# A change to a kernel

A Trainium2 kernel in raw Bass. Each change is traced through the code before it is run; then its result is given, and at the end why.

## The inputs

From the reference program:

~~~python
D_MODEL = 2048
BATCH = 1
SEQ = 256
DEPTH = 2
D_MIX = D_MODEL
GROUP = D_MIX // 4
MLA_HEADS = 4
MLA_NOPE = 128
MLA_ROPE = 64
MLA_V = GROUP // MLA_HEADS
MLA_QK = MLA_NOPE + MLA_ROPE
Q_LORA = 512
KV_LORA = 256
ROPE_BASE = 10000.0
ATT_BLOCK = 128
SC_WIDTH = GROUP
SC_K = 3
CF_WIDTH = GROUP
CF_K = 31
RET_HEADS = 4
RET_DV = GROUP // RET_HEADS
RET_DK = RET_DV // 2
RET_CHUNK = 128
D_FF = 5632
FFN_K = 3
PLE_DIM = 256
EPS = 1e-6
IN_SIZES = (Q_LORA, KV_LORA, MLA_ROPE,
            SC_WIDTH, SC_WIDTH, SC_WIDTH,
            CF_WIDTH, CF_WIDTH,
            RET_HEADS * RET_DK, RET_HEADS * RET_DK,
            RET_HEADS * RET_DV, RET_HEADS * RET_DV)
N_IN = sum(IN_SIZES)
F32 = jnp.float32
D_MIX_2 = D_MODEL
N_GROUPS = 4
GROUP_W = D_MIX_2 // N_GROUPS
HEAD_DIM = 128
N_HEADS = GROUP_W // HEAD_DIM
DIFF_QK_DIM = HEAD_DIM // 2
MOBA_BLOCK = 256
MOBA_TOPK = 3
MOBA_Q_CHUNK = 64
GLA_DK = HEAD_DIM // 2
GLA_DV = HEAD_DIM
GLA_RANK = 16
GLA_TAU = 16.0
Q_BLOCK = 128
def setup_inputs(seed=0):
    out = dict(first_inputs(seed))
    for name, value in second_inputs(seed + 1).items():
        if name != "x":
            out[name + "_2"] = value
    return out
def setup_inputs(seed=0):
    import zlib
    import numpy as np
    out = dict(_drawn_inputs(seed))
    spreads = {}
    factors = {'g_qa': 8.0,
     'g_kva': 8.0,
     'g_qn': 8.0,
     'g_kn': 8.0,
     'g_cf_ln': 5.729,
     'b_cf_ln': 6.252,
     'g_ret': 6.941,
     'g_ffn': 2.857,
     'g_pe': 8.0,
     'norm_g_2': 4.63,
     'fox_fb_2': 64.0,
     'diff_lam_2': 6.033,
     'diff_norm_g_2': 8.0,
     'gla_ba_2': 5.877,
     'gla_norm_g_2': 8.0,
     'final_norm_g_2': 7.635}
    for name, (base, spread) in spreads.items():
        noise = np.random.default_rng([zlib.crc32(name.encode()), seed]).standard_normal(out[name].shape)
        drawn = base * np.exp(spread * noise) if base else spread * noise
        out[name] = jnp.asarray(drawn.astype(out[name].dtype))
    for name, factor in factors.items():
        out[name] = (out[name] * factor).astype(out[name].dtype)
    return out
~~~

## The kernel

This version passes the check below. Parts that the changes do not touch are left out, as marked.

~~~python
from contextlib import ExitStack
import numpy as np
import concourse.bass as bass
from concourse import mybir
F32 = mybir.dt.float32
F32R = mybir.dt.float32r
I32 = mybir.dt.int32
ALU = mybir.AluOpType
ACT = mybir.ActivationFunctionType
AX = mybir.AxisListType.X
P = 128
T = 256
GROUP = 512
D = 2048
DC = D // P
L = 2
# ... lines 17 to 24 left out
RAW = 4
# ... lines 26 to 34 left out
    for base in range(0, P, group):
# ... lines 36 to 43 left out
    for base in range(0, P, group):
# ... lines 45 to 119 left out
    def add(key, name, l, kt, m, count, cols, k0=0):
# ... lines 121 to 152 left out
    return key[0] in ("zq", "zkr", "cfg", "cfa", "wo", "up", "down", "pg", "wout", "gla", "misc", "fox", "diff", "moba", "gates")
# ... lines 154 to 160 left out
def slabs_of(w, kt, m, cols, k0):
    if cols == [None]:
        w, cols = misc_columns(w), [0]
    if isinstance(cols[0], list):
        w, cols = np.concatenate([w[:, c:c + n] for c, n in cols[0]], 1), [0]
    rows = w[k0 * P:(k0 + kt) * P].reshape(kt, P, -1)
    return np.stack([rows[:, :, c:c + m].transpose(1, 0, 2).reshape(P, kt * m) for c in cols])
class Run:
    def __init__(self, slabs, kt, m, count, src, loop, first):
        self.slabs, self.kt, self.m, self.count, self.src, self.loop = slabs, kt, m, count, src, loop
        self.first = first
# ... lines 172 to 176 left out
def _build(nc, d, out, ctx):
    def sb(name, shape, dt=F32):
        return ctx.enter_context(nc.sbuf_tensor(name, shape, dt))
    x = sb("x", [P, DC, T])
    H = sb("H", [P, DC, 2 * T], F32R)
    area_raw = nc.sbuf_tensor("raw", [P, RAW, 2048], F32)
    raw = area_raw.__enter__()
    area_raw.__exit__(None, None, None)
    wlo = sb("wlo", [P, RAW, 2048], F32R)
    whi = sb("whi", [P, RAW, 2048], F32R)
# ... lines 187 to 192 left out
    g_qk = sb("g_qk", [P, L])
    trig = sb("trig", [P, 4, T])
    neglam = sb("neglam", [P, L])
    lamv = sb("lamv", [P, 8])
    wa2 = trig[0:16, 0:L, :]
    pT_hl = sb("pT_hl", [P, L, 2, 2 * T], F32R)
# ... lines 199 to 219 left out
    area_cq = nc.sbuf_tensor("cq", [P, 6, 2 * T], F32R)
    cq = area_cq.__enter__()
    area_cq.__exit__(None, None, None)
    area.__exit__(None, None, None)
    G = ctx.enter_context(nc.sbuf_tensor("G", [P, 2, GC, 2 * T], F32R))
    ctx.enter_context(nc.sbuf_tensor("rest_of_y", [P, 48 * T - 2 * GC * 2 * T], F32))
    bank = [ctx.enter_context(nc.psum_tensor(f"bank{b}", [P, 512], F32)) for b in range(4)]
    pS = ctx.enter_context(nc.psum_tensor("pS", [P, 512], F32))
    pT = ctx.enter_context(nc.psum_tensor("pT", [P, 512], F32))
    pO = ctx.enter_context(nc.psum_tensor("pO", [P, 512], F32))
    pX = ctx.enter_context(nc.psum_tensor("pX", [P, 512], F32))
    aux = [pS, pT, pO, pX]
    sems = {}
    def S(name):
        if name not in sems:
            sems[name] = ctx.enter_context(nc.semaphore(name))
        return sems[name]
    def C(name, a=0, b=None):
        at, w = CONST_AT[name]
        return cst[:, at + a:at + (w if b is None else b)]
# ... lines 240 to 243 left out
    HANDED = ("wo", "pg", "wout", "rg", "gates")
    runs, by, h_free = [], {}, {}
    sources = {"qn": cq, "qr": cq, "kv": cq[:, 4:6, :]}
    for key, _, _, kt, m, count, _, _ in slab_table():
        src = sources.get(key[0], H)
        if key[0] == "down":
            src = G[:, key[2] % 2]
        elif key[0] == "pe":
# ... lines 252 to 258 stand in the diff
        if key[0] in HANDED:
            h_free[key] = 3 * len(h_free)
        runs.append(by[key])
    def run_of(n):
        for r in runs:
            if r.first <= n < r.first + r.count:
                return r
        return None
    def groups(eng, r, tail):
        full = (r.count - max(tail, r.tail)) // 4 if r.loop else 0
# ... lines 269 to 276 left out
        for k in range(4 * full, r.count):
            yield k // 4, k % 4
    def at_run(r, i, j, ahead=0):
        return run_of(r.first + 4 * i + j + ahead) if isinstance(i, int) else r
    Y_ORDER = [list(range(DC)),
               [0, 1, 2, 3, 4, 5, 6, 7, 8, 9, 12, 13, 14, 15, 10, 11]]
    FIRST = (("zq", 0), ("zkr", 6), ("cfg", 7), ("cfa", 11), ("kv", 15), ("qn", 16), ("qr", 17), ("ret", 18),
             ("sc", 26), ("rg", 38))
    STAGES = [key for key, _ in FIRST]
    product = y[:, 12:12 + TAP_RING, :]
    MIXED = (("gla", 0), ("misc", 8), ("fox", 9), ("diff", 21), ("moba", 33), ("gates", 45))
    CHUNK = {"gla": 0, "fox": 8, "diff": 20, "moba": 0, "gates": 12}
# ... lines 289 to 291 left out
    fox_at = slice(32, 32 + 2 * HEADS)
    fox_f, fox_ln, fox_cum = sqacc[fox_at, :], sqtmp[fox_at, :], rstd[fox_at, :]
    fox_keys = z[fox_at, 0:HEADS, :]
    SWAP_8 = list(range(8, 16)) + list(range(8)) + list(range(16, 32))
    SWAP_16 = list(range(16, 32)) + list(range(16))
    def following(l):
        return ("g_mix", 1) if l == 0 else ("norm_g_2", 0)
    def advance(beside, stages=2):
        for _ in range(stages if beside is not None else 0):
            next(beside, None)
    def finish(beside):
        for _ in beside:
# ... lines 304 to 306 left out
    def _(sp):
# ... lines 308 to 311 left out
        for r in runs:
            for i, j in groups(sp, r, 0):
                n = r.first + j
                slot = n % RAW
                if not (isinstance(i, int) and n + 4 * i < RAW):
                    sp.wait_ge(S("slab_done"), n + 4 * i - RAW + 1)
                if isinstance(i, int) and n + 4 * i == 0:
                    continue
                src = r.slabs[bass.ds(4 * i + j, 1)].rearrange("a p w -> p (a w)")
                sp.dma_start(raw[:, slot, 0:r.kt * r.m], src).then_inc(S(f"raw{slot}"), 16)
# ... lines 322 to 327 left out
    def _(pool):
# ... lines 329 to 335 left out
        def square_sum(final, chunks=DC):
# ... lines 337 to 342 left out
            for c in range(chunks):
# ... lines 344 to 349 left out
                if c:
                    pool.wait_ge(S("pool_sq"), done["sq"])
                    ins = pool.tensor_tensor(sqacc[:], sqacc[:], sqtmp[:], ALU.add)
                    if c < chunks - 1:
# ... lines 354 to 359 left out
        def activations(l, g):
            r = by["up", l, g]
            base = (l * NG + g) * GC
            pool.wait_ge(S("square_sum"), done["norm"])
            for i, j in groups(pool, r, 2):
                if j % 2 == 0:
                    continue
# ... lines 367 to 373 left out
                pool.tensor_tensor(gg[:, T:2 * T], act_f[:], gg[:, 0:T].bitcast(F32),
                                   ALU.subtract).then_inc(S("g_ready"), 1)
        for l in range(L):
# ... lines 377 to 388 left out
            square_sum(slab_of(("wo", l)))
# ... lines 390 to 394 left out
        for l in range(L):
# ... lines 396 to 414 left out
    @block.tensor
    def _(pe):
        cnt = {}
# ... lines 418 to 426 stand in the diff
                    pe.wait_ge(S("evac"), n + 4 * i - 3)
                if free is not None:
                    free(j)
                b = bank[n % 4]
                for at in range(r.kt):
                    k = at if order is None else order[at]
                    if at == r.kt * 6 // 8:
                        advance(beside, 1)
                    if base is not None and at == r.kt // 2:
                        (within_first if key[0] in STAGES else within_slab)(key[1], base + 4 * i + j)
                    if operand is not None and j == 0 and (i == 0 if isinstance(i, int) else r.loop):
                        operand(k)
                    w = slice(k * r.m, (k + 1) * r.m)
                    if streams_both(key):
                        pe.matmul(b[0:r.m, :], whi[:, n % RAW, w], r.src[:, k, :], start=at == 0, stop=False)
                    else:
                        pe.matmul(b[0:r.m, 0:T], whi[:, n % RAW, w], r.src[:, k, 0:T], start=at == 0, stop=False)
                        pe.matmul(b[0:r.m, 0:T], whi[:, n % RAW, w], r.src[:, k, T:2 * T], start=False, stop=False)
                    last = pe.matmul(b[0:r.m, 0:T], wlo[:, n % RAW, w], r.src[:, k, 0:T], start=False,
                                     stop=at == r.kt - 1)
                    if key[0] in HANDED and isinstance(i, int) and 4 * i + j == r.count - 1 and at in (3, 7, 11):
                        last.then_inc(S("h_free"), 1)
                last.then_inc(S("slab_done"), 1)
                advance(beside, 1)
                if base is not None:
                    (behind_first if key[0] in STAGES else after_slab)(key[1], base + 4 * i + j)
        def both_units(l):
            r = by["pe", l]
            for u in range(2):
                n = r.first + u
# ... lines 457 to 464 stand in the diff
                            w = slice(8 * P * k + P * (2 * p + o), 8 * P * k + P * (2 * p + o + 1))
                            pe.matmul(dst, whi[:, n % RAW, w], r.src[:, k, 0:T], start=k == 0, stop=False,
                                      skip_group_check=True)
                            pe.matmul(dst, whi[:, n % RAW, w], r.src[:, k, T:2 * T], start=False, stop=False,
                                      skip_group_check=True)
                            last = pe.matmul(dst, wlo[:, n % RAW, w], r.src[:, k, 0:T], start=False, stop=k == 1,
                                             skip_group_check=True)
                    last.then_inc(S("slab_done" if p == 3 else "pe_out"), 1)
        def norm_sum():
            k = nth("norm")
            if k == 1:
                pe.wait_ge(S("x_squares"), 3)
# ... lines 477 to 482 left out
        def norm_beside(late=0):
            for _ in range(1 + late):
                yield
            norm_sum()
            yield
        def gate_norm(l):
            yield
            pe.wait_ge(S("evac"), by["pe", l].first + 2)
            norm_sum()
            yield
        def h_ready(base):
            return lambda c: pe.wait_ge(S("h_ready"), base + c + 1)
        def y_ready(base, block_):
            return lambda c: pe.wait_ge(S("h_ready"), base + Y_ORDER[block_].index(c) + 1)
        def pair_unit(key, banks, free):
# ... lines 498 to 500 left out
            pe.wait_ge(S("lo_ready"), n + 1)
            for p in range(outs // 2):
                pe.wait_ge(*free[p])
                b = bank[banks[p]]
                for o in range(2):
                    dst = b[:, o * T:(o + 1) * T]
                    for k in range(r.kt):
                        w = slice(r.m * k + P * (2 * p + o), r.m * k + P * (2 * p + o + 1))
                        pe.matmul(dst, whi[:, n % RAW, w], r.src[:, k, 0:T], start=k == 0, stop=False,
                                  skip_group_check=True)
                        pe.matmul(dst, whi[:, n % RAW, w], r.src[:, k, T:2 * T], start=False, stop=False,
                                  skip_group_check=True)
                        last = pe.matmul(dst, wlo[:, n % RAW, w], r.src[:, k, 0:T], start=False, stop=k == r.kt - 1,
                                         skip_group_check=True)
                last.then_inc(S("slab_done" if 2 * p + 2 == outs else "unit_out"), 1)
        def lora_sums(l):
            pe.wait_ge(S("lora_sq"), l + 1)
            for first, count, src in ((0, 4, w4[:, 0:4, :]), (2, 2, z[:, 12:14, :])):
                for t in range(2):
                    for c in range(count):
                        last = pe.matmul(pX[:, first + t:first + t + 1], src[:, c, t * P:(t + 1) * P], ones[:, 0:1],
                                         start=c == 0, stop=c == count - 1, skip_group_check=True)
            last.then_inc(S("lora_sums"), 1)
        def spread(places):
            pe.wait_ge(S("inverted"), nth("spread"))
            for dst, c in places:
                last = pe.matmul(dst, inv_rms[:, c:c + 1].to_broadcast([P, P]), C("ident"),
                                 start=True, stop=True, skip_group_check=True)
            last.then_inc(S("spread"), 1)
        def key_sums(l):
            pe.wait_ge(S("key_sq"), l + 1)
            for t in range(2):
                tok = slice(t * P, (t + 1) * P)
                pe.matmul(pX[:, 4 * t:4 * t + 4], z[0:64, 6, tok], ones[0:64, 0:4], start=True, stop=False,
                          skip_group_check=True)
                for h in range(HEADS):
                    last = pe.matmul(pX[:, 4 * t + h:4 * t + h + 1], w4[:, h, tok], ones[:, 0:1], start=False,
                                     stop=True, skip_group_check=True)
            last.then_inc(S("key_sums"), 1)
        def query_sums(l):
            pe.wait_ge(S("query_sq"), 2 * (l + 1))
            for t in range(2):
                tok = slice(t * P, (t + 1) * P)
                for p in range(2):
                    pe.matmul(pT[:, 4 * t + 2 * p:4 * t + 2 * p + 2], rstd[:, p * T + t * P:p * T + (t + 1) * P],
                              C("halves"), start=True, stop=False, skip_group_check=True)
                    for h in (2 * p, 2 * p + 1):
                        last = pe.matmul(pT[:, 4 * t + h:4 * t + h + 1], w4[:, h, tok], ones[:, 0:1], start=False,
                                         stop=True, skip_group_check=True)
            last.then_inc(S("query_sums"), 1)
        def turn_halves(lhs, srcs, to):
            for o, src in enumerate(srcs):
                last = pe.matmul(to[:, o * T:(o + 1) * T], lhs, src, start=True, stop=True, skip_group_check=True)
# ... lines 554 to 567 left out
        def ret_scores(l, h):
# ... lines 569 to 574 left out
            pe.matmul(pT[:, T:384], rk[:, P:T], rq[:, P:T], start=False, stop=True,
                      skip_group_check=True).then_inc(S("ret_scores"), 1)
# ... lines 577 to 622 left out
        def gla_levels(l, c, i):
# ... lines 624 to 631 left out
            for v in (2 * i, 2 * i + 1, 8)[0:3 if i == 3 else 2]:
                half = (LEVELS + (0,))[v]
                for e in range(2):
# ... lines 635 to 638 left out
                    if half >= 32:
                        for s in range(0, T, 2 * half):
                            kk, row = s // P, s % P
                            c0 = s + half if kk == 0 else T + s + half - P
                            last = pe.matmul(coarse[row:row + half, c0:c0 + half], ke[:, s:s + half],
                                             qe[:, s + half:s + 2 * half], start=False, stop=True,
                                             skip_group_check=True)
# ... lines 646 to 653 left out
        def gla_weighted(l, c):
            pe.wait_ge(S("gla_soft"), 2 * (2 * l + c + 1))
            pe.wait_ge(S("gla_mid"), 2 * l + c + 1)
            for e in range(2):
# ... lines 658 to 661 left out
                last = pe.matmul(right[:, 384:512], v[:, P:T], p[:, T:384], start=False, stop=True,
                                 skip_group_check=True)
# ... lines 664 to 684 left out
        def behind_first(l, s):
# ... lines 686 to 757 left out
        def after_slab(l, s):
            if s == 8:
                pe.wait_ge(S("evac"), by["gla", l].first + 8)
# ... lines 761 to 784 left out
            if 30 <= s < 38:
                h, u = (s - 30) // 2, s % 2
                pe.wait_ge(S("rope_pair"), 8 * l + (2 if h < 2 else 4))
                half = slice(64 * u, 64 * u + 64)
# ... lines 789 to 808 left out
            if 45 <= s < 49:
                h = s - 45
                scores([(z[:, h, :], z[:, 4 + h, :])], (S("rope_pair"), 8 * l + 8))
# ... lines 812 to 818 stand in the diff
            pe.wait_ge(S("cq_ready"), l + 1)
            pair_unit(("kv", l), [(n + p) % 4 for p in range(4)], [(S("evac"), n - 3 + p) for p in range(4)])
            pair_unit(("qn", l), [n % 4, (n + 1) % 4], [(S("unit_taken"), 4 * l + 1 + p) for p in range(2)])
            behind_first(l, 16)
            pair_unit(("qr", l), [(n + 2) % 4], [(S("unit_taken"), 4 * l + 3)])
            behind_first(l, 17)
            run(("ret", l), None, None, 18, free=lambda j, l=l, n=n: pe.wait_ge(
                *((S("unit_taken"), 4 * l + 4) if j else (S("evac"), n + 1))))
# ... lines 827 to 846 stand in the diff
            run(("wout", l), y_ready(hbase, 1), order=Y_ORDER[1])
            hbase += DC
        pe.wait_ge(S("square_sum"), nth("norm") - 1)
        for t in range(2):
            pe.matmul((pS, pT)[t][:, 0:1], sqacc[:, t * P:(t + 1) * P], ones[:, 0:1], start=True, stop=False,
                      skip_group_check=True)
        pe.wait_ge(S("last_square"), 1)
        for t in range(2):
            last = pe.matmul((pS, pT)[t][:, 0:1], w4[:, 0, t * P:(t + 1) * P], ones[:, 0:1], start=False, stop=True,
                             skip_group_check=True)
        last.then_inc(S("last_sums"), 1)
        pe.wait_ge(S("last_inverse"), 1)
        for t in range(2):
            last = pe.matmul(pX[:, t * P:(t + 1) * P], inv_rms[:, t:t + 1].to_broadcast([P, P]), C("ident"),
                             start=True, stop=True, skip_group_check=True)
        last.then_inc(S("last_spread"), 1)
    @block.scalar
    def _(act):
# ... lines 865 to 872 left out
        def split_hi(r, i, j, ahead):
            rr = at_run(r, i, j, ahead)
            if rr is None:
                return
            n = r.first + j + ahead
            if ahead and isinstance(i, int) and n + 4 * i == AHEAD:
                return
            w = rr.kt * rr.m
            act.wait_ge(S(f"raw{n % RAW}"), 16 * (n // RAW + 1 + i))
            act.activation(whi[:, n % RAW, 0:w], raw[:, n % RAW, 0:w], ACT.Copy).then_inc(S("hi_ready"), 1)
        def run(key, beside=None, base=None, last=None):
            r = by[key]
            for i, j in groups(act, r, AHEAD):
                if not (isinstance(i, int) and r.first + j + 4 * i == 0):
                    act.wait_ge(S("slab_done"), r.first + j + 4 * i)
                handing = last is not None and isinstance(i, int) and 4 * i + j == r.count - 1
                if handing:
                    last(0, 12)
                    yield i, j
                    last(12, DC)
                split_hi(r, i, j, AHEAD)
                if handing:
                    continue
                if base is not None:
                    (beside_first if key[0] in STAGES else beside_slab)(key[1], base + 4 * i + j)
                yield i, j
                advance(beside)
            act.wait_ge(S("slab_done"), r.first + r.count)
        def root(dst, src, mean):
            act.activation(dst, src, ACT.Sqrt, scale=mean, bias=eps[:]).then_inc(S("root"), 1)
# ... lines 903 to 905 left out
        def h_hi(src, name, base):
            for c in range(DC):
                if name:
                    act.wait_ge(S(name), base + c + 1)
                act.activation(H[:, c, 0:T], src(c), ACT.Copy).then_inc(S("h_hi"), 1)
        def x_hi(g, l, name, base, lo=0, hi=DC, handed=None):
            for c in range(lo, hi):
                if handed is not None:
                    r = by[handed]
                    act.wait_ge(*((S("h_free"), h_free[handed] + c // 4 + 1) if c < (10 if handed[0] == "wout" else 12)
                                  else (S("slab_done"), r.first + r.count)))
                act.wait_ge(*((S(f"x_in{c // 4}"), 16) if name == "x_in" else (S(name), base + c + 1)))
                act.activation(H[:, c, 0:T], x[:, c, :], ACT.Copy, scale=col(g, l, c)).then_inc(S("h_hi"), 1)
# ... lines 919 to 926 left out
        def take_values(chunk, frm):
            act.wait_ge(S("values_turned"), nth("values"))
            act.activation(z[:, chunk:chunk + 2, :].rearrange("p a t -> p (a t)"), frm[:], ACT.Copy).then_inc(S("values"), 1)
        def take_head_probs():
            act.wait_ge(S("probs_turned"), nth("take"))
            act.wait_ge(S("head_pv"), nth("v") - 1)
            act.activation(probT[:], pT[:, 0:384], ACT.Copy).then_inc(S("probT"), 1)
        def take_o(dst):
            act.wait_ge(S("head_pv"), cnt["v"])
            act.activation(dst, pO[:, 0:T], ACT.Copy).then_inc(S("o_taken"), 1)
        def squares(dst, src, name, wait):
            act.wait_ge(*wait)
            act.activation(dst, src, ACT.Square).then_inc(S(name), 1)
        def beside_first(l, s):
# ... lines 941 to 944 left out
            if s == 5:
                squares(w4[:], z[:, 0:4, :], "lora_part", (S("evac"), by["zq", l].first + 6))
# ... lines 947 to 957 left out
            if s == 8:
                act.wait_ge(S("lora_f32"), l + 1)
                act.activation(cq[:, :, 0:T], z[:, 0:6, :], ACT.Copy).then_inc(S("cq_hi"), 1)
# ... lines 961 to 992 left out
            if s == 37:
                squares(z[:, 16:20, :], z[:, 24:28, :], "cf_sq", (S("cf_centred"), 4 * (l + 1)))
            if s == 38:
# ... lines 996 to 1001 stand in the diff
                                   bias=col("b_cf_ln", l, c)).then_inc(S("cf_y"), 1)
            if 38 <= s:
                act.wait_ge(S("evac"), by["rg", l].first + s - 37)
                act.activation(z[:, 12 + s - 38, :], z[:, 12 + s - 38, :], ACT.Silu).then_inc(S("silu"), 1)
            if s == 40:
                act.wait_ge(S("evac"), by["sc", l].first + 12)
                act.wait_ge(S("cf_y"), 4 * (l + 1))
                for c in range(12):
                    act.wait_ge(S("h_free"), h_free["rg", l] + c // 4 + 1)
                    act.activation(H[:, c, 0:T], y[:, c, :], ACT.Copy).then_inc(S("h_hi"), 1)
            if s == 41:
                for c in range(12, 16):
                    act.wait_ge(S("ret_gated"), 4 * l + c - 11)
                    act.wait_ge(S("slab_done"), by["rg", l].first + 4)
                    act.activation(H[:, c, 0:T], y[:, c, :], ACT.Copy).then_inc(S("h_hi"), 1)
            if 13 <= s < 29:
                advance(tapping[-1], 4 if s < 28 else 100)
        def tap_products(l):
            for c in POOL_CF:
# ... lines 1021 to 1025 left out
                for s in range(1, 31):
# ... lines 1027 to 1029 left out
                    act.activation(product[:, n % TAP_RING, s:T], u[:, 0:T - s], ACT.Copy,
                                   scale=col("w_cf", l, (30 - s) * 4 + c)).then_inc(S("cf_product"), 1)
                    yield
        def set_up():
            act.wait_ge(S("angles"), 4)
            act.activation(trig[:], trig[:], ACT.Sin).then_inc(S("trig"), 1)
# ... lines 1036 to 1042 stand in the diff
            act.wait_ge(S("slab_done"), r.first)
            act.wait_ge(S("evac"), r.first)
            for p in range(pairs):
                act.wait_ge(S("unit_out"), 4 * key[1] + (p if key[0] == "kv" else 3) + 1)
                b = bank[(by["kv", key[1]].first + p) % 4]
                act.activation(z[:, chunk + 2 * p:chunk + 2 * p + 2, :].rearrange("p a t -> p (a t)"), b[:],
                               ACT.Copy).then_inc(S("unit_taken"), 1)
# ... lines 1050 to 1062 left out
        def gla_mid(pair):
# ... lines 1064 to 1066 left out
            for e in range(2):
                last = act.activation(soft[:, e, P:T], (pS, pT)[e][:, P:T], ACT.Copy, scale=0.125)
            last.then_inc(S("gla_mid"), 1)
        def gla_take(l, c):
            act.wait_ge(S("gla_pv"), 2 * l + c + 1)
            for e in range(2):
                left, right = ((pS, pT), (pX, pO))[e]
                act.activation(y[:, 12 + 2 * c + e, 0:P], left[:, 384:512], ACT.Copy)
                last = act.activation(y[:, 12 + 2 * c + e, P:T], right[:, 384:512], ACT.Copy)
# ... lines 1076 to 1082 left out
        def silu(l, first, count, done):
            act.wait_ge(S("evac"), by["gates", l].first + done)
            act.activation(z[:, first:first + count, :], z[:, first:first + count, :],
# ... lines 1086 to 1136 left out
        def y_split(l, k):
            act.wait_ge(S("y_gated"), 16 * l + (k + 5 if k < 10 else k - 9 if k < 14 else k + 1))
            c = Y_ORDER[1][k]
            act.activation(H[:, c, 0:T], y[:, c, :], ACT.Copy).then_inc(S("h_hi"), 1)
        def scaled_outputs(lo, hi):
            for c in range(lo, hi):
                act.wait_ge(S("evac"), by["wout", L - 1].first + c + 1)
                if c == DC - 1:
                    act.activation(w4[:, 0, :], x[:, c, :], ACT.Square).then_inc(S("last_square"), 1)
                act.activation(z[:, c, :], x[:, c, :], ACT.Copy,
                               scale=col("final_norm_g_2", 0, c)).then_inc(S("scaled_x"), 1)
        act.dma_start(cols[:], d["cols"]).then_inc(S("cols_in"), 16)
        r0 = runs[0]
        split_hi(r0, 0, 0, 0)
        act.wait_ge(S("cols_in"), 16)
        x_hi("g_mix", 0, "x_in", 0)
        act.dma_start(cst[:], d["const"]).then_inc(S("const_in"), 16)
# ... lines 1154 to 1166 stand in the diff
                    unit(("kv", l), 3, 8)
                if key == "qn":
                    unit(("qn", l), 1, 0)
                for _ in run((key, l), None, base):
                    pass
            for _ in run(("wo", l), last=lambda lo, hi, l=l: x_hi("g_ffn", l, "evac", by["wo", l].first, lo, hi, ("wo", l))):
                pass
            for g in range(NG + 1):
                if g < NG:
                    base = (l * NG + g) * GC
                    for i, j in run(("up", l, g)):
                        pair = base + 2 * i + j // 2
                        if g == 0 and isinstance(i, int) and i == 0 and j == 0:
                            norm()
                        if j % 2 == 0:
                            act.wait_ge(S("evac"), by["up", l, g].first + 4 * i + j + 1)
                            act.activation(tmp[:, 2, :], tmp[:, 1, :], ACT.Silu).then_inc(S("gate_silu"), 1)
                        else:
                            act.wait_ge(S("act_f32"), 1 + pair + 1)
                            act.activation(G[:, g % 2, bass.ds(2 * i + j // 2, 1), 0:T].rearrange("p a t -> p (a t)"),
                                           act_f[:], ACT.Copy).then_inc(S("g_hi"), 1)
                if g:
                    def handing(lo, hi, l=l):
                        x_hi("g_pe", l, "evac", by["down", l, NG - 1].first, lo, hi)
                    for _ in run(("down", l, g - 1), last=handing if g == NG else None):
                        pass
# ... lines 1193 to 1199 stand in the diff
                if isinstance(i, int) and i == 0 and j == 0:
                    norm()
                act.wait_ge(S("evac"), by["pg", l].first + 4 * i + j + 1)
                act.activation(tmp[:, 1, :], tmp[:, 0, :], ACT.Sigmoid).then_inc(S("pe_gate"), 1)
            norm()
        act.wait_ge(S("probT"), 8 * L)
# ... lines 1206 to 1208 left out
        for l in range(L):
            for key, base in MIXED:
                for _ in run((key, l), None, base):
# ... lines 1212 to 1214 left out
            handing = scaled_outputs
            if l == 0:
                def handing(lo, hi):
                    x_hi("norm_g_2", 1, "evac", by["wout", 0].first, lo, hi, ("wout", 0))
            for _ in run(("wout", l), last=handing):
# ... lines 1220 to 1227 left out
    def _(dve):
# ... lines 1229 to 1236 left out
        def split_lo(r, i, j, ahead):
            rr = at_run(r, i, j, ahead)
            if rr is None:
                return
            n = r.first + j + ahead
            if ahead and isinstance(i, int) and n + 4 * i == AHEAD:
                return
            w = rr.kt * rr.m
            dve.wait_ge(S("hi_ready"), n + 4 * i + 1)
            dve.tensor_tensor(wlo[:, n % RAW, 0:w], raw[:, n % RAW, 0:w], whi[:, n % RAW, 0:w].bitcast(F32),
                              ALU.subtract).then_inc(S("lo_ready"), 1)
# ... lines 1248 to 1260 stand in the diff
                if base is not None:
                    (after_first if key[0] in STAGES else after_split)(key[1], base + 4 * i + j)
                advance(beside)
        def folded(dst, b, m=P):
            return dve.tensor_reduce(dst, b[0:m, :].rearrange("p (h t) -> p t h", h=2), AX, ALU.add)
        def to_z(key, chunk, m=P, scaled=True, beside=None, base=None, taps=None):
            for i, j, b in run(key, beside, base):
                advance(taps, 0 if 4 * i + j == 0 else 2)
# ... lines 1269 to 1271 left out
                    dve.tensor_tensor(o, o, rms[0:m, :], ALU.mult).then_inc(S("evac"), 1)
                elif scaled:
                    dve.tensor_tensor(o, b[0:m, 0:T], rms[0:m, :], ALU.mult).then_inc(S("evac"), 1)
                else:
                    dve.tensor_copy(o, b[0:m, 0:T]).then_inc(S("evac"), 1)
# ... lines 1277 to 1285 left out
        def x_lo(g, l, lo=0, hi=DC):
            h0 = DC * ((cnt["h"] if lo else nth("h")) - 1)
            for c in range(lo, hi):
                dve.wait_ge(S("h_hi"), h0 + c + 1)
                dve.scalar_tensor_tensor(H[:, c, T:2 * T], x[:, c, :], col(g, l, c), H[:, c, 0:T].bitcast(F32),
                                         ALU.mult, ALU.subtract).then_inc(S("h_ready"), 1)
        def scaled(dst, b, m=P):
            return dve.tensor_tensor(dst, b[0:m, 0:T], rms[0:m, :], ALU.mult)
        def y_lo(block_, lo, hi):
            for k in range(lo, hi):
                c = Y_ORDER[block_][k]
                dve.wait_ge(S("h_hi"), DC * cnt["h"] + k + 1)
                dve.tensor_tensor(H[:, c, T:2 * T], y[:, c, :], H[:, c, 0:T].bitcast(F32),
                                  ALU.subtract).then_inc(S("h_ready"), 1)
        def residual(key, last=None):
            for i, j, b in run(key, last=last):
                xc = x[:, bass.ds(4 * i + j, 1), :].rearrange("p a t -> p (a t)")
                link_in_loop(dve.tensor_tensor(xc, xc, b[:, 0:T], ALU.add), i, j)
                dve.tensor_tensor(xc, xc, b[:, T:2 * T], ALU.add).then_inc(S("evac"), 1)
# ... lines 1305 to 1309 left out
        def loops_end(r, per=1):
            cnt["looplink"] = cnt.get("looplink", 0) + r.count * per
# ... lines 1312 to 1319 left out
        def probs(lam=None, unit=0):
            if lam is None:
# ... lines 1322 to 1368 left out
        def lora_low(l):
            dve.wait_ge(S("cq_hi"), l + 1)
            dve.tensor_tensor(cq[:, :, T:2 * T], z[:, 0:6, :], cq[:, :, 0:T].bitcast(F32),
                              ALU.subtract).then_inc(S("cq_ready"), 1)
# ... lines 1373 to 1376 left out
        def key_rope(l):
            dve.wait_ge(S("rotated"), nth("rot"))
            dve.wait_ge(S("trig"), 1)
            dve.scalar_tensor_tensor(small2[:], small[:], col("g_kn", l, 1), trig[:, 0, :], ALU.mult, ALU.mult)
            link(dve.tensor_tensor(tmp[:, 1, :], pO[:, 0:T], trig[:, 1, :], ALU.mult))
            link(dve.tensor_tensor(small2[:], small2[:], tmp[:, 1, :], ALU.add), "key_rope")
        def keys_scaled(l):
            dve.wait_ge(S("spread"), nth("spread"))
            dve.wait_ge(S("g_qk"), l + 1)
            for p, px in enumerate((pX, pO)):
# ... lines 1387 to 1389 left out
                for e in range(2):
                    half = slice(64 * e, 64 * e + 64)
                    ins = dve.tensor_tensor(z[half, 6 + p, :], small2[half, :], px[half, e * T:(e + 1) * T], ALU.mult)
            ins.then_inc(S("keys_scaled"), 1)
        def query_turned(l):
# ... lines 1395 to 1397 left out
            cos, sin = (trig[:, a, :].rearrange("p (a t) -> p a t", a=1).to_broadcast([P, 2, T]) for a in range(2))
# ... lines 1399 to 1427 left out
            dve.tensor_tensor(y[:, 12 + h, :], y[:, 12 + h, :], z[:, 12 + h, :], ALU.mult).then_inc(S("ret_gated"), 1)
        def after_first(l, s):
            if l == 0 and 2 <= s < 12:
# ... lines 1431 to 1439 stand in the diff
            if s == 7:
                lora_scaled(l)
            if s == 8:
# ... lines 1443 to 1455 left out
            if s in (23, 24):
                first = 16 + 2 * (s - 23)
                rope_two(z[:, first:first + 2, :], trig[:, 2, :], trig[:, 3, :], pX)
# ... lines 1459 to 1484 left out
        def decay_logs(l):
            dve.wait_ge(S("fox_ln"), l + 1)
            dve.wait_ge(S("decay_ln"), l + 1)
            dve.scalar_tensor_tensor(fox_f, fox_f, 0.0, fox_ln, ALU.min, ALU.subtract).then_inc(S("fox_log"), 1)
            for c in range(2):
                link(dve.scalar_tensor_tensor(tmp[:, c, :], tmp[:, c, :], 0.0, w4[:, c, :], ALU.min, ALU.subtract))
# ... lines 1491 to 1508 left out
        def level_diffs(c, i, n):
            if n:
                dve.wait_ge(S("level_ready"), n)
            for u in range(2):
# ... lines 1513 to 1515 left out
                ins = dve.tensor_tensor(decays[:, u, :].rearrange("p (n w) -> p n w", w=2 * half), cum, ref, ALU.subtract)
# ... lines 1517 to 1552 left out
        def gated(l, first, gate, count, scale=1.0):
# ... lines 1554 to 1617 left out
        def setup():
# ... lines 1619 to 1626 left out
            for g in range(2):
                link(dve.tensor_scalar(tmp[:, 2, :], z[:, 23, :], inv[:, g:g + 1], None, ALU.mult))
                for s, shift in ((0, 0.25), (1, 0.0)):
                    a, nn, r = tmp[:, 2, :], tmp[:, 3, :], trig[:, 2 * g + s, :]
                    link(dve.tensor_scalar(nn, a, 1.0 / (2 * PI), shift, ALU.mult, ALU.add))
                    link(dve.tensor_scalar(nn, nn, magic, None, ALU.add))
                    link(dve.tensor_scalar(nn, nn, magic, None, ALU.subtract))
# ... lines 1634 to 1641 left out
            for l in range(L):
# ... lines 1643 to 1645 left out
            yield
        def setup_end():
            dve.wait_ge(S("lam_exp"), 1)
            for l in range(L):
                li = 0.8 - 0.6 * float(np.exp(-0.3 * l))
                link(dve.tensor_scalar(neglam[:, l:l + 1], lamv[:, 5 + 2 * l:6 + 2 * l], lamv[:, 4 + 2 * l:5 + 2 * l],
                                       -li, ALU.subtract, ALU.add))
# ... lines 1653 to 1661 stand in the diff
        dve.wait_ge(S("cols_in"), 16)
        x_lo("g_mix", 0)
        split_lo(r0, 0, 1, 0)
        split_lo(r0, 0, 2, 0)
        for a, b, n in ((0, 4, 2), (8, 12, 4), (0, 8, 0)):
            dve.wait_ge(*((S("x_square"), n) if n else (S("x_squares"), 2)))
            dve.tensor_tensor(y[:, a:a + 4, :], y[:, a:a + 4, :], y[:, b:b + 4, :], ALU.add).then_inc(S("x_squares"), 1)
        split_lo(r0, 0, 3, 0)
        inverse()
        for l in range(L):
            for key, base in FIRST[:2]:
                if key == "zq":
                    to_z((key, l), 0, base=base)
                else:
                    for i, j, b in run((key, l), None, base):
                        link(folded(small[:], b))
                        dve.tensor_tensor(small[:], small[:], rms[:], ALU.mult).then_inc(S("evac"), 1)
            to_z(("cfg", l), 8, base=7)
            taps = cf_taps(l)
            for i, j, b in run(("cfa", l), None, 11):
                c = 4 * i + j
                dve.wait_ge(S("cf_gate"), 4 * l + c + 1)
                link(folded(z[:, 28 + c, :], b))
# ... lines 1685 to 1691 stand in the diff
                    dve.tensor_copy(z[:, chunk:chunk + 2, :].rearrange("p a t -> p (a t)"),
                                    bank[at % 4][:]).then_inc(S("evac"), 1)
                    advance(taps, 3)
            to_z(("ret", l), 16, base=18, taps=taps)
            for i, j, b in run(("sc", l), None, 26):
# ... lines 1697 to 1703 stand in the diff
                    c = k - 8
                    link(scaled(tmp[:, 3, :], b))
                    u, o = z[:, 8 + c, :], tmp[:, 2, :]
                    link(dve.tensor_tensor(u, u, tmp[:, 3, :], ALU.mult))
# ... lines 1708 to 1711 left out
                    dve.tensor_tensor(y[:, 4 + c, :], y[:, 4 + c, :], o, ALU.mult).then_inc(S("evac"), 1)
            to_z(("rg", l), 12, base=38)
            nth("h")
            residual(("wo", l), lambda lo, hi, l=l: x_lo("g_ffn", l, lo, hi))
            for g in range(NG + 1):
                if g < NG:
                    base = (l * NG + g) * GC
                    wc = col_at["w_ffn_conv", l] + g * GC
                    for i, j, b in run(("up", l, g)):
# ... lines 1721 to 1726 left out
                        dve.wait_ge(S("evac"), by["up", l, g].first + 4 * i + j)
                        if g == 0 and isinstance(i, int) and i == 0 and j == 0:
# ... lines 1729 to 1735 left out
                                                 ALU.mult, ALU.add).then_inc(S("evac"), 1)
                    loops_end(by["up", l, g], 4)
                if g:
# ... lines 1739 to 1745 stand in the diff
                k = 4 * i + j
                if isinstance(i, int) and i == 0 and j == 0:
                    inverse()
                link_in_loop(folded(tmp[:, 0, :], b), i, j, 2, 0)
                dve.tensor_tensor(tmp[:, 0, :], tmp[:, 0, :], rms[:], ALU.mult).then_inc(S("evac"), 1)
# ... lines 1751 to 1755 left out
            loops_end(by["pg", l], 2)
            inverse()
        for l in range(L):
            for key, base in MIXED:
                if key == "misc":
                    for i, j, b in run((key, l), None, base):
                        link(folded(small[0:64, :], b, 64))
                        dve.tensor_tensor(small[0:64, :], small[0:64, :], rms[0:64, :], ALU.mult).then_inc(S("evac"), 1)
# ... lines 1764 to 1777 left out
def kernel(**inputs):
# ... lines 1779 to 1782 left out
    slabs = {slab_name(key): slabs_of(inputs[name][l], kt, m, cols, k0)
             for key, name, l, kt, m, count, cols, k0 in slab_table()}
    laid = {"const": np.concatenate(list(CONST.values()), 1), "tables": TABLES, "cols": packed_vectors(inputs),
            "x": inputs["x"][0].reshape(T, DC, P).transpose(2, 1, 0).reshape(P, DC * T),
            "p": inputs["p"][:, 0].reshape(L, T, 2, P).transpose(3, 0, 2, 1).reshape(P, L * 2 * T),
# ... lines 1788 to 1796 left out
~~~

## The check

Each version is built for the chip and then run in the instruction-level simulator with its race detector on. The run must end, and the outputs must be finite and agree with the reference within bounds. A version can fail by a data race, a semaphore race, a deadlock, NaN or inf, wrong values, a read of memory that it has not written, or a refusal by the build. The simulator fills memory that was never written with NaN and refuses most reads of bytes that still belong to an earlier tile.

## Change 1, to the kernel above

~~~diff
--- before.py
+++ after.py
@@ -252,7 +252,7 @@
             src = pT_hl[:, key[1]]
         loop = key[0] in ("wo", "up", "down", "pg", "wout")
         by[key] = Run(d[slab_name(key)], kt, m, count, src, loop, sum(r.count for r in runs))
-        if key[0] == "pg" or key[0] == "up" and key[2] == 0:
+        if key[0] in ("pg", "wo") or key[0] == "up" and key[2] == 0:
             by[key].head = 1
         if key[0] in HANDED[:3] or key[0] == "down" and key[2] == NG - 1:
             by[key].tail = 4
@@ -418,9 +418,44 @@
         def nth(name):
             cnt[name] = cnt.get(name, 0) + 1
             return cnt[name]
-        def run(key, operand=None, beside=None, base=None, free=None, order=None):
+        def high_first(key, h_base, order):
             r = by[key]
+            rank = list(range(r.kt)) if order is None else [order.index(c) for c in range(r.kt)]
+            chunks = list(range(r.kt)) if order is None else order
+            for u in range(2):
+                n = r.first + u
+                pe.wait_ge(S("lo_ready"), n + 1)
+                if n >= 4:
+                    pe.wait_ge(S("evac"), n - 3)
+                b = bank[n % 4]
+                for k in chunks:
+                    if u == 0:
+                        pe.wait_ge(S("h_hi"), h_base + rank[k] + 1)
+                    w = slice(k * r.m, (k + 1) * r.m)
+                    pe.matmul(b[:, 0:T], whi[:, n % RAW, w], r.src[:, k, 0:T], start=k == chunks[0], stop=False,
+                              skip_group_check=True)
+                    pe.matmul(b[:, 0:T], wlo[:, n % RAW, w], r.src[:, k, 0:T], start=False, stop=k == chunks[-1],
+                              skip_group_check=True)
+            for u in range(2):
+                n = r.first + u
+                b = bank[n % 4]
+                for k in chunks:
+                    if u == 0:
+                        pe.wait_ge(S("h_ready"), h_base + rank[k] + 1)
+                    last = pe.matmul(b[:, T:2 * T], whi[:, n % RAW, k * r.m:(k + 1) * r.m], r.src[:, k, T:2 * T],
+                                     start=k == chunks[0], stop=k == chunks[-1], skip_group_check=True)
+                last.then_inc(S("slab_done"), 1)
+        def run(key, operand=None, beside=None, base=None, free=None, order=None, high=None):
+            r = by[key]
+            if high is not None:
+                high_first(key, high, order)
+                advance(beside, 4)
+                if base is not None:
+                    for u in range(2):
+                        (behind_first if key[0] in STAGES else after_slab)(key[1], base + u)
             for i, j in groups(pe, r, 0):
+                if high is not None and isinstance(i, int) and 4 * i + j < 2:
+                    continue
                 n = r.first + j
                 pe.wait_ge(S("lo_ready"), n + 4 * i + 1)
                 if not (isinstance(i, int) and n + 4 * i < 4):
@@ -457,8 +492,8 @@
                 pe.wait_ge(S("lo_ready"), n + 1)
                 for p in range(4):
                     if u == 0:
-                        pe.wait_ge(S("evac"), r.first - 1 + min(p, 1))
-                    b = aux[p] if u else bank[(r.first + 2 + p) % 4]
+                        pe.wait_ge(S("evac"), r.first - 3 + p)
+                    b = aux[p] if u else bank[(r.first + p) % 4]
                     for o in range(2):
                         dst = b[:, o * T:(o + 1) * T]
                         for k in range(2):
@@ -812,7 +847,7 @@
         pe.wait_ge(S("pool_const"), 4)
         hbase = 0
         for l in range(L):
-            run(("zq", l), h_ready(hbase), None, 0)
+            run(("zq", l), h_ready(hbase), None, 0, high=hbase if l else None)
             for key, base in FIRST[1:4]:
                 run((key, l), None, None, base)
             n = by["kv", l].first
@@ -827,20 +862,21 @@
             for key, base in FIRST[8:]:
                 run((key, l), None, None, base)
             hbase += DC
-            run(("wo", l), y_ready(hbase, 0), order=Y_ORDER[0])
+            run(("wo", l), y_ready(hbase, 0), order=Y_ORDER[0], high=hbase)
             hbase += DC
             for g in range(NG + 1):
                 if g < NG:
-                    run(("up", l, g), h_ready(hbase) if g == 0 else None, norm_beside() if g == 0 else None)
+                    run(("up", l, g), None, norm_beside() if g == 0 else None, high=hbase if g == 0 else None)
                 if g:
                     run(("down", l, g - 1), lambda c, g=g: pe.wait_ge(S("g_ready"), 1 + (l * NG + g) * GC))
             hbase += DC
             pe.wait_ge(S("p_ready"), 4)
             both_units(l)
-            run(("pg", l), h_ready(hbase), gate_norm(l), free=lambda j, l=l: pe.wait_ge(S("pe_taken"), 6 * l + 1 + min(j, 2)))
+            run(("pg", l), h_ready(hbase), gate_norm(l), free=lambda j, l=l: pe.wait_ge(
+                *((S("pe_taken"), 6 * l + 3) if j != 1 else (S("evac"), by["pe", l].first + 1))))
             hbase += DC
         for l in range(L):
-            run(("gla", l), h_ready(hbase), norm_beside(), 0)
+            run(("gla", l), None, norm_beside(), 0, high=hbase)
             for key, base in MIXED[1:]:
                 run((key, l), None, None, base)
             hbase += DC
@@ -996,6 +1032,8 @@
                 act.wait_ge(S("cf_sums"), l + 1)
                 act.activation(inv_rms[:, 0:2], pX[:, 0:2], ACT.Sqrt, scale=1.0 / 512, bias=eps[:]).then_inc(S("root"), 1)
             if s == 40:
+                if l == 0:
+                    act.wait_ge(S("p_ready"), 4)
                 for c in range(4):
                     act.wait_ge(S("cf_scaled"), 4 * l + c + 1)
                     act.activation(y[:, 8 + c, :], z[:, 24 + c, :], ACT.Silu,
@@ -1036,7 +1074,7 @@
             act.wait_ge(S("lam_sums"), 4)
             act.activation(lamv[:, 4:8], lamv[:, 0:4], ACT.Exp).then_inc(S("lam_exp"), 1)
             act.wait_ge(S("p_in"), 16)
-            act.activation(pT_hl[:, :, :, 0:T], z[:, 16:20, :].rearrange("p (l c) t -> p l c t", l=L),
+            act.activation(pT_hl[:, :, :, 0:T], y[:, 8:12, :].rearrange("p (l c) t -> p l c t", l=L),
                            ACT.Copy).then_inc(S("p_hi"), 1)
         def unit(key, pairs, chunk):
             r = by[key]
@@ -1154,13 +1192,14 @@
         act.dma_start(z[:, 20:22, :].rearrange("p l t -> p (l t)"),
                       d["diff_lam_2"].rearrange("l a e -> (l a e)").partition_broadcast(P)).then_inc(S("small_in"), 16)
         act.dma_start(z[:, 22, :].bitcast(I32), d["positions"][0].partition_broadcast(P)).then_inc(S("small_in"), 16)
-        act.dma_start(z[:, 16:20, :].rearrange("p a t -> p (a t)"), d["p"]).then_inc(S("p_in"), 16)
         split_hi(r0, 0, 1, 0)
         split_hi(r0, 0, 2, 0)
         for k in range(4):
             act.activation(y[:, 4 * k:4 * k + 4, :], x[:, 4 * k:4 * k + 4, :], ACT.Square).then_inc(S("x_square"), 1)
         split_hi(r0, 0, 3, 0)
         norm()
+        act.wait_ge(S("x_squares"), 3)
+        act.dma_start(y[:, 8:12, :].rearrange("p a t -> p (a t)"), d["p"]).then_inc(S("p_in"), 16)
         for l in range(L):
             for key, base in FIRST:
                 if key == "kv":
@@ -1193,7 +1232,7 @@
             for _, u in run(("pe", l)):
                 for p in range(3):
                     act.wait_ge(S("pe_out"), 6 * l + 3 * u + p + 1)
-                    b = aux[p] if u else bank[(by["pe", l].first + 2 + p) % 4]
+                    b = aux[p] if u else bank[(by["pe", l].first + p) % 4]
                     act.activation(z[:, 8 * u + 2 * p:8 * u + 2 * p + 2, :].rearrange("p a t -> p (a t)"), b[:],
                                    ACT.Copy).then_inc(S("pe_taken"), 1)
             for i, j in run(("pg", l), last=lambda lo, hi, l=l: x_hi(*following(l), "gated", DC * l, lo, hi, ("pg", l))):
@@ -1248,13 +1287,10 @@
         def run(key, beside=None, base=None, last=None):
             r = by[key]
             for i, j in groups(dve, r, AHEAD):
-                handing = last is not None and isinstance(i, int) and 4 * i + j == r.count - 1
-                if handing:
-                    last(0, 12)
                 dve.wait_ge(S("slab_done"), r.first + j + 4 * i + 1)
                 yield i, j, bank[(r.first + j) % 4]
-                if handing:
-                    last(12, DC)
+                if last is not None and isinstance(i, int) and 4 * i + j == r.count - 1:
+                    last(0, DC)
                 if base is not None:
                     (before_first if key[0] in STAGES else before_split)(key[1], base + 4 * i + j)
                 split_lo(r, i, j, AHEAD)
@@ -1431,9 +1467,9 @@
                 advance(setting, 1)
             if l == 0 and s == 11:
                 finish(setting)
-            if l == 0 and s == 13:
+            if l == 0 and s == 31:
                 setup_end()
-            if s == 13:
+            if s == 15:
                 key_rope(l)
             if s == 6:
                 invert(4)
@@ -1653,9 +1689,8 @@
             dve.wait_ge(S("p_hi"), 1)
             for k in range(4):
                 hl = pT_hl[:, k // 2, k % 2, :]
-                dve.tensor_tensor(hl[:, T:2 * T], z[:, 16 + k, :], hl[:, 0:T].bitcast(F32),
+                dve.tensor_tensor(hl[:, T:2 * T], y[:, 8 + k, :], hl[:, 0:T].bitcast(F32),
                                   ALU.subtract).then_inc(S("p_ready"), 1)
-            dve.wait_ge(S("trig"), 1)
         setting = setup()
         r0 = runs[0]
         split_lo(r0, 0, 0, 0)
@@ -1685,7 +1720,7 @@
                 link(dve.tensor_tensor(z[:, 28 + c, :], z[:, 28 + c, :], rms[:], ALU.mult))
                 dve.tensor_tensor(z[:, 28 + c, :], z[:, 28 + c, :], z[:, 8 + c, :], ALU.mult).then_inc(S("evac"), 1)
                 if c:
-                    advance(taps, 5)
+                    advance(taps, 5 if c == 1 else 3)
             n = by["kv", l].first
             for key, base, at, chunk in (("kv", 15, n + 3, 14), ("qn", 16, n + 1, 2), ("qr", 17, n + 2, 4)):
                 for _ in run((key, l), None, base):
@@ -1697,7 +1732,7 @@
                 k = 4 * i + j
                 if k == 8:
                     finish(taps)
-                advance(taps, 3)
+                advance(taps, 4)
                 if k < 8:
                     scaled(y[:, 4 + k, :] if k < 4 else z[:, 4 + k, :], b).then_inc(S("evac"), 1)
                 else:
@@ -1739,7 +1774,7 @@
                     residual(("down", l, g - 1),
                              (lambda lo, hi, l=l: x_lo("g_pe", l, lo, hi)) if g == NG else None)
             for i, j, _ in run(("pe", l)):
-                b = pX if j else bank[(by["pe", l].first + 5) % 4]
+                b = pX if j else bank[(by["pe", l].first + 3) % 4]
                 dve.tensor_copy(z[:, 8 * j + 6:8 * j + 8, :].rearrange("p a t -> p (a t)"), b[:]).then_inc(S("evac"), 1)
             dve.wait_ge(S("pe_taken"), 6 * (l + 1))
             for i, j, b in run(("pg", l), last=lambda lo, hi, l=l: x_lo(*following(l), lo, hi)):
~~~

### Trace

1. Hunks in order.
   - `wo` gets `head = 1`.
   - PE gains `high_first`: two banks, `h_hi`, `h_ready`, `slab_done`. `run` gains `high`.
   - `both_units` starts at bank `r.first + p`, with new `evac` waits.
   - `zq` (l=1), `wo`, `up` (g=0) and `gla` use `high`. `pg` gets a new `free`.
   - ACT waits `p_ready` at s == 40. `p` moves from `z[:, 16:20]` to `y[:, 8:12]`, with its DMA issued after `x_squares` 3.
   - ACT and DVE take the `pe` banks at their new positions.
   - DVE `run` calls `last(0, DC)` once, after the yield.
   - `setup_end` moves from s 13 to 31 and `key_rope` from 13 to 15. The final `trig` wait of `setup_end` goes, and tap counts change.

2. `high_first`, slabs. Does holding two slabs starve the splitters? The early return at `n + 4 * i == AHEAD`, with slabs 0 to 3 split up front, fits AHEAD = 3. For a run starting at R, slabs R and R+1 are split at steps R-3 and R-2 of the previous run. For `zq`, `up` and `gla`, both `lo_ready` waits are therefore met before DVE enters the hand-over. No cycle appears.

3. `high_first`, PSUM. The first loop accumulates hi and lo weights into `b[:, 0:T]`; the second starts `b[:, T:2 * T]` in the same bank. The Trainium skill's PSUM page says a first matmul clears written bits over the whole bank, but not data. The 0:T group has already finished, so the sum survives and `folded` adds both halves. Units R and R+1 use different banks, guarded by `evac` n-3. All four keys satisfy `streams_both`. Values are sound.

4. `high_first`, counts. `hbase` for `wo` at l=0 is 16, so chunk 0 waits `h_hi` 17 and chunk 15 waits 32. ACT increments once per chunk in the same order. `zq` at l=1 gets 64, after four stages. `gla` at l=0 gets 128. Each wait matches its producer. The main loop skips units 0 and 1 because `head` keeps i = 0 an integer for `wo` and `up`. The `within_first` and `within_slab` hooks for those two units are no longer called; their bodies are left out.

5. `norm_beside` under `advance(beside, 4)`: its first step yields, then `norm_sum` runs, then it ends. `slab_done` has already been raised for both units, so DVE reaches its read and ACT reaches `norm()`. Closed.

6. `both_units`: bank `(first + p) % 4` last held slab first+p-4, whose evacuation makes `evac` first+p-3, the new wait exactly. ACT takes p = 0..2 and DVE takes `first + 3`. `pg` starts at first+2: j=0 needs p=2 (`pe_taken` 6l+3), j=1 needs DVE's first copy (`evac` first+1), and j=2,3 need p=0,1, covered by 6l+3. Closed.

7. DVE `last(0, DC)`: `x_lo` with lo = 0 calls `nth("h")` once, so h0 is unchanged. ACT's last chunk needs the last `evac` (`gated` for `pg`), given inside the yield before `x_lo`. Closed.

8. `key_rope` keeps `dve.wait_ge(S("trig"), 1)`, so removing the wait in `setup_end` leaves trig ordered for DVE. `small2` is read by `keys_scaled` on DVE, later. What PE next writes to `pO` is left out.

9. `p` in `y[:, 8:12]`, start. The squares fill all of `y`; the third `x_squares` increment follows the last read of `y[:, 8:12]`, and ACT waits 3 before the DMA. The start is closed.

10. `p` in `y[:, 8:12]`, lifetime. The bytes must hold from the DMA to `p_ready` at s 31. The ring begins at `y[:, 12]` and `sc` uses `y[:, 4:8]`; s == 40 has its new wait. Does `cq` touch them? `cq` is `[P, 6, 2 * T]`, exactly 12 chunks of T. It is entered and exited at once, as `raw` is so that `wlo` may lie on it. Then `area` is exited and `G` plus `rest_of_y` reserve 48T, the size of z (32 chunks) plus y (16). That fits `area` being z, y already released behind it, and `cq` laid on `y[:, 0:12]`. The ring starting at 12 agrees. The declaration of `y` is left out, so this is an inference from printed sizes.

11. Under that layout, `cq[:, 4:6]` is `y[:, 8:12]`. At s == 8 ACT runs `act.activation(cq[:, :, 0:T], z[:, 0:6, :], ...)` after waiting `lora_f32`, and no printed line there waits `p_in`. `p_in` is awaited only at the end of `set_up`, behind `lam_sums` 4, and DVE's setup steps run until `finish(setting)` at s 11. The DMA write and ACT's write of the same bytes are then unordered. DVE's `y[:, 8 + k, :]` read at 31 would also take cq data. The old place, `z[:, 16:20]`, had no such overlap with `cq`.

12. Tap counts: `finish(taps)` at k == 8 absorbs any redistribution. Closed.

13. Weighing: the matmul reshaping, banks and counters close. The open danger is the new home of `p`, live from the first slab to s 31 across the life of `cq`. The inferred overlay gives first an unordered DMA write against ACT's `cq` write, with wrong `p` low parts behind it. The forecast is a data race, with real doubt because the declaration of `y` is not printed.

Verdict before the run: it fails with a data race (chance of passing: 42 in 100).

### Result

The version failed with a data race.

~~~text
RaceCondition: Single-core race (core 0)
WRITE(cq) without proper synchronization with prior op WRITE(y) that updates p_in to 16, but this WRITE only waited on p_in >= 0. The prior op is SDMA packets on HWDGE queue of Activation (qActDynamicHW) engines 0,1,2,3,4,5,6,7,8,9,10,11,12,13,14,15 (#4 on engine 0).
Prior Instruction I-19443 : ACT DMACopy wait:S[x_squares]>=3 out=[dt.float32@y_set+2048:[[4096, 128], [1, 1024]]] in=[dt.float32@in_p_set:[[1024, 128], [1, 1024]]] queue=qActDynamicHW mode=Copy oob_is_err=True cce_op=AluOpType.bypass single_packet=False ant_dge_precooked=True  update:S[p_in]+=16
Current Instruction I-19482 : ACT Activation wait:S[lora_f32]>=1 out=[dt.float32r@cq_set:[[3072, 128], [512, 6], [1, 256]]] in=[dt.float32@z_set:[[8192, 128], [1, 1536]], 0, 1, 0] func=ActivationFunctionType.Copy  update:S[cq_hi]++1
~~~

## Trying a fix

Step 11 found it: prior I-19443 is the `p` DMA into `y[:, 8:12]` (`y_set+2048`), signalling `p_in` 16; current I-19482 is the `cq[:, :, 0:T]` Copy, waiting only `lora_f32`. Waiting alone would leave `p` overwritten, so load and its copy must follow the `qr` reads.

~~~diff
--- before.py
+++ after.py
@@ -1053,4 +1053,8 @@
                     act.wait_ge(S("slab_done"), by["rg", l].first + 4)
                     act.activation(H[:, c, 0:T], y[:, c, :], ACT.Copy).then_inc(S("h_hi"), 1)
+            if l == 0 and s == 29:
+                act.wait_ge(S("p_in"), 16)
+                act.activation(pT_hl[:, :, :, 0:T], y[:, 8:12, :].rearrange("p (l c) t -> p l c t", l=L),
+                               ACT.Copy).then_inc(S("p_hi"), 1)
             if 13 <= s < 29:
                 advance(tapping[-1], 4 if s < 28 else 100)
@@ -1074,7 +1078,4 @@
             act.wait_ge(S("lam_sums"), 4)
             act.activation(lamv[:, 4:8], lamv[:, 0:4], ACT.Exp).then_inc(S("lam_exp"), 1)
-            act.wait_ge(S("p_in"), 16)
-            act.activation(pT_hl[:, :, :, 0:T], y[:, 8:12, :].rearrange("p (l c) t -> p l c t", l=L),
-                           ACT.Copy).then_inc(S("p_hi"), 1)
         def unit(key, pairs, chunk):
             r = by[key]
@@ -1199,6 +1200,4 @@
         split_hi(r0, 0, 3, 0)
         norm()
-        act.wait_ge(S("x_squares"), 3)
-        act.dma_start(y[:, 8:12, :].rearrange("p a t -> p (a t)"), d["p"]).then_inc(S("p_in"), 16)
         for l in range(L):
             for key, base in FIRST:
@@ -1207,4 +1206,6 @@
                 if key == "qn":
                     unit(("qn", l), 1, 0)
+                if key == "ret" and l == 0:
+                    act.dma_start(y[:, 8:12, :].rearrange("p a t -> p (a t)"), d["p"]).then_inc(S("p_in"), 16)
                 for _ in run((key, l), None, base):
                     pass
~~~

ACT's `qr` run ends on `slab_done`, after PE's last `cq` read, so the DMA before `ret` is ordered. The copy at s 29 precedes DVE's `p_hi` wait at s 31, and `p_ready` still guards s 40, so no cycle appears. The risks are a left-out use of `y[:, 8:12]` between s 18 and 31, and a second fault in the reshaped matmuls that this race hid. Both are moderate, and passing remains more likely. Chance of passing: 70 in 100.

The patched version passed the check.

The pass bears out the load after the `qr` reads and the `p_hi` copy at s 29; no run tested them apart, and the patched version was not run on a chip. It cures the fault: `p` enters `y[:, 8:12]` once `cq` is dead. It gives up overlapping the load with the first stages. The try's "must follow the `qr` reads" is too strict: `p` could have stayed in `z[:, 16:20]`, and no printed line rules out (not run) loading `p` into `y[:, 8:12]` and finishing both the high copy and DVE's low subtraction before the first `cq` write. The left-out uses of `y` were guessed at.

## Why change 1 failed

The deciding rule is from the Trainium skill's DMA page: data has landed only once the full semaphore increment is awaited, and issuing the DMA and the later write from ACT does not order them. Before change 1, `z[:, 16:20]` kept `p` off the bytes of `cq`. A chip would be harmed: late data corrupts `cq`, while early data is overwritten before `p` is copied (not run).

The trace in hindsight. Step 11 decided it, resting on the overlay that step 10 inferred without the declaration of `y`. The message settles that `cq` and `y[:, 8:12]` overlap and that no `p_in` wait came before the `cq` write.

Step 3 names `folded` for all four keys, which is false for `wo`: its bank is added by `residual`, which adds `b[:, 0:T]` and `b[:, T:2 * T]` in turn, so the step's conclusion stands.

The counts hold on recount: `hbase` 16, 64 and 128, `evac` first+p-3, `pe_taken` 6l+3, and `x_squares` 3. Step 2's AHEAD = 3 is inferred, its definition being left out. The patched version leaves `high_first`, the new banks and the hand-over as change 1 made them and passes, so steps 3 to 7 met no failure there.

The second fault, `p` overwritten by `cq`, is absent from the patched version.

To carry over. When a change moves staged data into another buffer, list every tensor laid over those bytes, released allocations included, and check each one's writes between the DMA and the last read. Have the completion semaphore of a DMA into such bytes awaited, directly or through a chain of waits, before any later read or write of them.
